# A change to a kernel

A Trainium2 kernel in Tile. Each change is traced through the code before it is run; then its result is given, and at the end why.

## The inputs

From the reference program:

~~~python
D_MODEL = 1024
BATCH = 1
SEQ = 256
DEPTH = 1
PLE_DIM = 256
EPS = 1e-6
GLA_HEADS = 4
GLA_DK = 64
GLA_DV = 128
GLA_LOWRANK = 16
GLA_TAU = 16.0
GLA_CHUNK = 64
DIFF_HEADS = 4
DIFF_DH = 64
DIFF_DV = 2 * DIFF_DH
ROPE_THETA = 500000.0
ROPE_DIM = DIFF_DH // 4
Q_BLOCK = 128
N_GROUPS = 4
EXPERTS_PER_GROUP = 8
N_EXPERTS = N_GROUPS * EXPERTS_PER_GROUP
TOP_K = 2
D_EXPERT = 256
SPLIT_SIZES = (
    GLA_HEADS * GLA_DK,
    GLA_HEADS * GLA_DK,
    GLA_HEADS * GLA_DV,
    GLA_HEADS * GLA_DV,
    GLA_LOWRANK,
    DIFF_HEADS * 2 * DIFF_DH,
    DIFF_HEADS * 2 * DIFF_DH,
    DIFF_HEADS * DIFF_DV,
    D_MODEL,
    D_MODEL,
)
D_IN = sum(SPLIT_SIZES)
kernel_name = "hybrid_gla_diffattn_hmoe_block"
~~~

The reference program's inputs, by name, type and shape:

~~~text
x: float32 [1, 256, 1024]
p: float32 [1, 1, 256, 256]
positions: int32 [1, 256]
attn_norm: float32 [1, 1024]
w_in: float32 [1, 1024, 5136]
w_a2: float32 [1, 16, 256]
b_a: float32 [1, 256]
gla_norm: float32 [1, 128]
lambda_q1: float32 [1, 64]
lambda_k1: float32 [1, 64]
lambda_q2: float32 [1, 64]
lambda_k2: float32 [1, 64]
diff_subln: float32 [1, 128]
w_branch_a: float32 [1, 512, 1024]
w_branch_b: float32 [1, 512, 1024]
w_out: float32 [1, 1024, 1024]
ffn_norm: float32 [1, 1024]
w_router_group: float32 [1, 1024, 4]
b_router_group: float32 [1, 4]
w_router_expert: float32 [1, 1024, 32]
b_router_expert: float32 [1, 32]
w_gate: float32 [1, 32, 1024, 256]
w_up: float32 [1, 32, 1024, 256]
w_down: float32 [1, 32, 256, 1024]
w_ple: float32 [1, 256, 1024]
ple_norm: float32 [1, 1024]
w_ple_gate: float32 [1, 1024, 1024]
final_norm: float32 [1024]
~~~

## The kernel

This version passes the check below. Parts that the changes do not touch are left out, as marked.

~~~python
from contextlib import ExitStack
import numpy as np
import concourse.bass as bass
import concourse.tile as tile
from concourse import mybir
from concourse.masks import make_identity
from concourse._compat import with_exitstack
F32 = mybir.dt.float32
F32R = mybir.dt.float32r
BF16 = mybir.dt.bfloat16
I32 = mybir.dt.int32
U32 = mybir.dt.uint32
AF = mybir.ActivationFunctionType
ALU = mybir.AluOpType
AX = mybir.AxisListType
PSUM = bass.MemoryType.PSUM
P = 128
T = 256
NT = T // P
D = 1024
KC = D // P
EPS = 1e-6
LAMBDA_INIT = 0.2
NEG = -3.0e38
NE = 32
CAP = 32
NQ = NE // 4
FE = 256
NSLOT = 22
NFREE = NSLOT - 11
EVERY = 3
LATE = 2
WARM = 4, 4, 2, 1, 2, 2, 2
LAG = 7
DUM1, DUM2, DUM3 = 2, 3, 0
C_GQK, C_GV, C_GR, C_AL = 0, 512, 1024, 1536
C_DQ, C_DK, C_DV, C_GA, C_GB = 1552, 2064, 2576, 3088, 4112
class Ordered:
    def __init__(self, tc, engine):
        self.tc, self.engine, self.on = tc, engine, True
    def __getattr__(self, name):
        def call(*args, **kwargs):
            ins = getattr(self.engine, name)(*args, **kwargs)
            return self.tc.keep_in_program_order(ins) if self.on else ins
        return call
@with_exitstack
# ... lines 47 to 52 left out
):
# ... lines 54 to 57 left out
    cst = ctx.enter_context(tc.tile_pool(name="cst", bufs=1))
    slots = ctx.enter_context(tc.tile_pool(name="slots", bufs=1))
    psa = ctx.enter_context(tc.tile_pool(name="psa", bufs=4, space=PSUM))
    psb = ctx.enter_context(tc.tile_pool(name="psb", bufs=4, space=PSUM))
    stage = ExitStack()
    wst = stage.enter_context(tc.tile_pool(name="wst", bufs=3))
    def slot(k, shape, dtype, name):
        return slots.tile([P] + shape, dtype, tag=f"S{k}", name=name)
    def acc_bank(name):
        return psa.tile([P, 512], F32, tag="pa", name=name)
    def bank(name):
        return psb.tile([P, 512], F32, tag="pb", name=name)
    V, A, E, Y, Q = (Ordered(tc, e) for e in (nc.vector, nc.scalar, nc.tensor, nc.sync, nc.gpsimd))
    def col(t, a):
        return a[:, t:t + 1]
    xh = cst.tile([P, NT, D], F32, name="xh")
# ... lines 74 to 83 left out
    rts = tmp[:, 512:1024].rearrange("p (i h n) -> p i h n", i=4, h=16)
    Y.dma_start(xh[:, 0, :], xs[0:P, :])
    Y.dma_start(av, attn_norm[0].rearrange("(k p) -> k p", p=P))
    Y.dma_start(xh[:, 1, :], xs[P:2 * P, :])
    Q.dma_start(posi, positions[0].rearrange("(t p) -> t p", p=P))
    wr = cst.tile([P, KC, 40], F32, name="wr")
    brt = cst.tile([P, 40], F32, name="brt")
    warm = cst.tile([P, 1], F32, name="warm")
# ... lines 92 to 97 left out
    ident = cst.tile([P, P], F32, name="ident")
    make_identity(nc, ident)
    halfpi = cst.tile([P, 1], F32, name="halfpi")
# ... lines 101 to 111 left out
    ind = cst.tile([P, 2], F32, name="ind")
# ... lines 113 to 118 left out
    cmask = cst.tile([P, P], F32, name="cmask")
    Q.memset(cmask, 0.0)
    Q.affine_select(cmask, cmask, pattern=[[-1, P]], compare_op=ALU.is_ge, fill=NEG, base=0, channel_multiplier=1)
    iota = cst.tile([P, NE], F32, name="iota")
    Q.iota(iota, pattern=[[1, NE]], base=0, channel_multiplier=0, allow_small_or_imprecise_dtypes=True)
    def rsqrt_steps(y, ss, scale):
        n = y.shape[-1]
        v = cst.tile([P, 8], F32, tag="rs_v", name="rs_v", bufs=2)[:, 0:n]
        a = cst.tile([P, 8], F32, tag="rs_a", name="rs_a", bufs=2)[:, 0:n]
        V.tensor_scalar(v, ss, scale, EPS, ALU.mult, ALU.add)
        yi = y.bitcast(I32)
        V.tensor_scalar(yi, v.bitcast(I32), 1, None, ALU.logical_shift_right)
        V.tensor_scalar(yi, yi, -1.0, float(0x5F3759DF), ALU.mult, ALU.add)
        V.tensor_scalar(v, v, -0.5, None, ALU.mult)
        for _ in range(3):
            yield 1
            if n == 1:
                V.scalar_tensor_tensor(a, y, v, y, ALU.mult, ALU.mult)
            else:
                V.tensor_tensor(a, y, y, ALU.mult)
                V.tensor_tensor(a, a, v, ALU.mult)
            V.scalar_tensor_tensor(y, a, 1.5, y, ALU.add, ALU.mult)
    def rsqrt(ss, n, scale, name):
        y = cst.tile([P, n], F32, tag=f"rs_{name}", name=f"{name}_y")
        for _ in rsqrt_steps(y, ss, scale):
            pass
        return y
# ... lines 146 to 148 left out
    for q in range(NQ):
        tiles += [("gu", q, k) for k in range(KC)] + [("d", q, j) for j in range(4) if q < NQ - LATE]
    for j in range(4):
        tiles += [("dq", NQ - LATE + c, j) for c in range(LATE)] + [("wg", 0, j)]
    wtiles = {}
    order = iter(range(len(tiles)))
    def slot_of(i):
        return ring[i] if i < len(ring) else ring2[(i - len(ring)) % len(ring2)]
    halves = []
    def refill(n=1, whole=True):
        for _ in range(n):
            i = next(order, None)
            if i is None:
                break
# ... lines 163 to 169 left out
            elif kind == "dq":
# ... lines 171 to 173 left out
                halves.extend((dst[:, 4 * e:4 * e + 4, :], src[:, 4 * e:4 * e + 4, :]) for e in range(2))
            else:
                wtiles[tiles[i]] = flat
                src = (w_down[4 * q + j] if kind == "d" else w_ple_gate[j * 256:(j + 1) * 256, :]).rearrange("(k p) n -> p k n", p=P)
                halves.extend([(flat, src)] if whole and kind == "d" else [(flat[:, k, :], src[:, k, :]) for k in range(2)])
        while whole and halves:
            Y.dma_start(*halves.pop(0))
    def split(hi, lo, src, gain):
        if gain is None:
            return (A.activation(hi, src, AF.Copy),
                    V.tensor_tensor(lo, src, hi.bitcast(F32), ALU.subtract))
        return (A.activation(hi, src, AF.Copy, scale=gain),
                V.scalar_tensor_tensor(lo, src, gain, hi.bitcast(F32), ALU.mult, ALU.subtract))
    xT = [slot(i, [KC, T], F32R, f"xT{i}") for i in range(2)]
    sinT = cst.tile([P, NT, 8], F32, name="sinT")
    cosT = cst.tile([P, NT, 8], F32, name="cosT")
    def wait(n):
        for _ in range(n):
            yield 1
    def small_loads():
        yield from wait(6)
        for dst, src in ((wa2, w_a2), (babc, b_a.to_broadcast([P, 256])), (vecs[0:8, :], ffn_norm[0].rearrange("(k p) -> k p", p=P)), (vecs[8:9, :], gla_norm), (vecs[9:10, :], diff_subln),
                         *((lams[:, j, :], l.to_broadcast([P, 64])) for j, l in enumerate((lambda_q1, lambda_k1, lambda_q2, lambda_k2)))):
            yield 1
            Y.dma_start(dst, src)
    def rope_steps():
# ... lines 200 to 207 left out
        MAGIC = 12582912.0
        Q.tensor_scalar(rnd, ang, float(np.float32(1.0 / (2 * np.pi))), MAGIC, ALU.mult, ALU.add)
        Q.tensor_scalar(rnd, rnd, MAGIC, None, ALU.subtract)
        c1 = 201.0 / 32.0
        c2 = 253.0 / 131072.0
        c3 = float(np.float32(2 * np.pi - c1 - c2))
        for c in (c1, c2, c3):
            Q.tensor_scalar(tmpa, rnd, -c, None, ALU.mult)
            Q.tensor_tensor(ang, ang, tmpa, ALU.add)
        Q.tensor_scalar(ang, ang, 3.1415925, -3.1415925, ALU.min, ALU.max)
        yield from wait(4)
# ... lines 219 to 226 left out
    def x_transposed():
        for q in range(2):
            for t in range(NT):
                xps[q, t] = bank(f"pxT{t}{q}")
                for j in range(4):
                    E.transpose(xps[q, t][:, j * P:(j + 1) * P], xh[:, t, (4 * q + j) * P:(4 * q + j + 1) * P], ident)
    def x_parts(k):
        q, j = k // 4, k % 4
        for t in range(NT):
            split(xT[0][:, k, t * P:(t + 1) * P], xT[1][:, k, t * P:(t + 1) * P], xps[q, t][:, j * P:(j + 1) * P], g_attn[:, k:k + 1])
    scr = cst.tile([P, P], BF16, name="scr")
    ssx = cst.tile([P, NT], F32, name="ssx")
    rstd = []
    ready = []
    def until(what):
        while what not in ready:
            yield 1
    def x_norm():
        yield from wait(4)
        for t in range(NT):
            yield 1
            A.activation(xsq, xh[:, t, :], AF.Square, accum_out=ssx[:, t:t + 1])
        rstd.append(cst.tile([P, NT], F32, name="rstd"))
        yield 1
        yield from rsqrt_steps(rstd[0], ssx, 1.0 / D)
        yield 1
        for t in range(NT):
            A.activation(gqk[t], gqk_acc[t], AF.Copy, scale=col(t, rstd[0]))
        ready.append("rstd")
    units, raws, parts, fill = [], {}, {}, list(range(NFREE))
    back, side = lanes = [[], []]
    def raw_load(i):
        if i < len(units) and i not in raws and i not in parts and i >= state["i"]:
            src, kc, n, name = units[i][0]
            raws[i] = wst.tile([P, kc, n], F32, tag="w_raw", name=f"{name}_r", bufs=4)
            Y.dma_start(raws[i], src.rearrange("(k p) n -> p k n", p=P))
    def part(i):
        if i < len(units) and i not in parts:
            src, kc, n, name = units[i][0]
            if i < KC:
                x_parts(i)
            parts[i] = [wst.tile([P, kc, n], F32R, tag=f"w_{c}", name=f"{name}_{c}") for c in "hl"]
            split(parts[i][0], parts[i][1], raws.pop(i), None)
    def step(n=1, lane=0):
        for _ in range(n):
            gens = lanes[lane]
            while gens:
                try:
                    waits[lane] = next(gens[0]) or 2
                    break
                except StopIteration:
                    gens.pop(0)
    def both(*gens):
        gens = list(gens)
        while gens:
            for g in list(gens):
                try:
                    next(g)
                except StopIteration:
                    gens.remove(g)
            yield 1
# ... lines 288 to 313 left out
    def mm3(acc, a, b, first, last):
        E.matmul(acc, a[0], b[0], start=first, stop=False)
        E.matmul(acc, a[1], b[0], start=False, stop=False)
        E.matmul(acc, a[0], b[1], start=False, stop=last)
    def stream(aT, nk, w, c0, name, done, mk=acc_bank):
        acc = []
        def emit(k):
            def f(ws):
                if k == 0:
                    acc.extend(mk(f"{name}_{t}") for t in range(NT))
                for t in range(NT):
                    mm3(acc[t], [a[:, k, t * P:(t + 1) * P] for a in aT], [w_[:, 0, :] for w_ in ws], k == 0, k == nk - 1)
            return f
        for k in range(nk):
            units.append(((w[k * P:(k + 1) * P, c0:c0 + 512], 1, 512, f"{name}_{k}"), emit(k),
                          (lambda: done(acc)) if k == nk - 1 else None))
    def proj(c0, dst, name, then=None):
        def done(acc):
            for t in range(NT):
                A.activation(dst[t], acc[t], AF.Copy, scale=col(t, rstd[0]))
            if then is not None:
                back.append(then())
        stream(xT, KC, w_in, c0, name, done)
# ... lines 337 to 348 left out
    gains = cst.tile([P, 10], F32, name="gains")
    g_ffn, g_gla = gains[:, 0:8], gains[:, 8:9]
    g_diff = cst.tile([P, 1], F32, name="g_diff")
    nlam = cst.tile([P, 1], F32, name="nlam")
    def small_steps():
        pv = bank("pv2")
        E.transpose(pv[:, 0:10], vecs, ident[0:10, 0:10])
        V.tensor_copy(gains, pv[:, 0:10])
        V.tensor_scalar(g_diff, gains[:, 9:10], 1.0 - LAMBDA_INIT, None, ALU.mult)
        V.tensor_tensor(lams[:, 0::2, :], lams[:, 0::2, :], lams[:, 1::2, :], ALU.mult)
        V.tensor_reduce(lsum, lams[:, 0::2, :], AX.X, ALU.add)
        yield 1
        A.activation(lsum, lsum, AF.Exp)
        V.tensor_tensor(nlam, lsum[:, 1:2], lsum[:, 0:1], ALU.subtract)
        V.tensor_scalar(nlam, nlam, LAMBDA_INIT, None, ALU.subtract)
        yield 1
# ... lines 365 to 367 left out
    def forget(k0):
        def f(ws):
            if k0 == 0:
                pal.append(acc_bank("pal"))
            for k in range(k0, k0 + 4):
                mm3(pal[0][:, 0:T], [w[:, k - k0, :] for w in ws], [a[:, k, :] for a in xT], k == 0, k == KC - 1)
            if k0:
                V.tensor_copy(alT, pal[0][0:16, 0:T])
        return f
    def log_gate():
        yield from until("rstd")
        for t in range(NT):
            pl = bank(f"pl{t}")
            E.matmul(pl[:, 0:256], alT[:, t * P:(t + 1) * P], wa2, start=True, stop=True)
            V.scalar_tensor_tensor(xl[:, t, :], pl[:, 0:256], col(t, rstd[0]), babc, ALU.mult, ALU.add)
        A.activation(la, xl, AF.Abs)
        A.activation(la, la, AF.Exp, scale=-1.0)
# ... lines 385 to 389 left out
    for k0 in range(0, KC, 4):
        units.append(((w_in[k0 * P:(k0 + 4) * P, C_AL:C_AL + P], 4, P, f"w_al{k0}"), forget(k0),
                      (lambda: side.append(log_gate())) if k0 else None))
    gla = slot(3, [2048], F32, "gla")
    sts = gla[:, 0:1536].rearrange("p (i h j v) -> p i h j v", i=3, h=2, j=2)
# ... lines 395 to 398 left out
    decT = cst.tile([P, 2, 2 * NT], F32, name="decT")
# ... lines 400 to 403 left out
    ssa = cst.tile([P, NT, 4], F32, name="ssa")
    def gla_steps():
        yield from until("la")
        for t in range(NT):
# ... lines 408 to 435 left out
            yield 1
            for c in range(2 if t < NT - 1 else 1):
                rc = slice(64 * c, 64 * c + 64)
                pu = bank(f"pu{t}{c}")
# ... lines 440 to 443 left out
                for j in range(2):
                    r = slice(64 * j, 64 * j + 64)
                    for hp in range(2):
                        src = pu[r, hp * P:(hp + 1) * P]
                        if states[-1] is None:
                            V.tensor_copy(st[r, hp, j, :], src)
                        else:
                            V.scalar_tensor_tensor(st[r, hp, j, :], states[-1][r, hp, j, :],
                                                           decT[r, hp, 2 * t + c:2 * t + c + 1], src, ALU.mult, ALU.add)
                states.append(st)
            yield
        for t in range(NT):
            po = bank(f"po{t}")
            cs = [c for c in range(2) if states[2 * t + c] is not None]
            def intra(h, c=None):
                r = slice(0, P) if c is None else slice(64 * c, 64 * c + 64)
                E.matmul(po[r, h * P:(h + 1) * P], attT[t][:, h, r], gv[t][:, h * P:(h + 1) * P], start=h == 0,
                                 stop=h == 3 and c not in cs)
# ... lines 462 to 469 left out
            for h in range(4):
                A.activation(scr, po[:, h * P:(h + 1) * P], AF.Square, accum_out=ssa[:, t, h:h + 1])
            V.tensor_copy(oa[t].rearrange("p h v -> p (h v)"), po)
            yield 1
# ... lines 474 to 479 left out
    ssb = cst.tile([P, NT, 4], F32, name="ssb")
    def rotate():
        for t in range(NT):
# ... lines 483 to 491 left out
            Q.tensor_tensor(x1, rt[0], rt[1], ALU.subtract)
            Q.tensor_tensor(x2, rt[2], rt[3], ALU.add)
        return diff_steps()
    def diff_steps():
# ... lines 496 to 507 left out
        mx = cst.tile([P, NT, 8], F32, name="mx")
        sm = cst.tile([P, NT, 8], F32, name="sm")
        def scores(t):
            nk, s = t + 1, ss[t]
            per = 512 // (nk * P)
            for g in range(8 // per):
# ... lines 514 to 521 left out
                if nk > 1:
                    A.activation(sl[:, :, 0:(nk - 1) * P], pv3[:, :, 0:(nk - 1) * P], AF.Copy)
                V.tensor_tensor(sl[:, :, (nk - 1) * P:], pv3[:, :, (nk - 1) * P:], cmask.unsqueeze(1).to_broadcast([P, per, P]), ALU.add)
                V.tensor_reduce(mx[:, t, g * per:(g + 1) * per], sl, AX.X, ALU.max)
                V.tensor_scalar(mx[:, t, g * per:(g + 1) * per], mx[:, t, g * per:(g + 1) * per], -0.125, None, ALU.mult)
                yield 1
        def exps(t):
            for hc in range(8):
                A.activation(ss[t][:, hc, :], ss[t][:, hc, :], AF.Exp, scale=0.125, bias=mx[:, t, hc:hc + 1], accum_out=sm[:, t, hc:hc + 1])
                if hc % 2:
                    yield 1
        def weights(t):
            s = ss[t]
            V.reciprocal(sm[:, t], sm[:, t])
            V.tensor_scalar(sm[:, t, 4:8], sm[:, t, 4:8], nlam, None, ALU.mult)
            for h in range(4):
                V.tensor_scalar(s[:, 4 + h, :], s[:, 4 + h, :], sm[:, t, 4 + h:5 + h], None, ALU.mult)
                V.scalar_tensor_tensor(s[:, h, :], s[:, h, :], sm[:, t, h:h + 1], s[:, 4 + h, :], ALU.mult, ALU.add)
                yield 1
        def outputs(t):
# ... lines 542 to 555 left out
            for h in range(4):
                A.activation(scr, po[:, h * P:(h + 1) * P], AF.Square, accum_out=ssb[:, t, h:h + 1])
                if h == 1:
                    yield 1
# ... lines 560 to 573 left out
    def gate_r(acc):
        for t in range(NT):
            A.activation(sr[t], acc[t], AF.Copy, scale=col(t, rstd[0]))
        back.append(head_steps(1))
    def gate_ab(b, n):
        def done(acc):
            if b == n == 0:
                sgr.append(slot(7, [NT, 512], F32, "sgr"))
                A.activation(sgr[0], dvs[:, 2:4, :], AF.Sigmoid)
                side.append(head_steps(0))
            for t in range(NT):
                A.activation(sg[t][:, b, n * 512:(n + 1) * 512], acc[t], AF.Sigmoid, scale=col(t, rstd[0]))
        return done
    oTs, sgr = {}, []
    def head_steps(b):
        o, ss = ((oa, ssa), (ob, ssb))[b]
        r = cst.tile([P, 4 * NT], F32, name=f"ro{b}")
# ... lines 591 to 626 left out
    def branch(b, n):
        def done(acc):
            for t in range(NT):
                sl = sg[t][:, b, n * 512:(n + 1) * 512]
                V.tensor_tensor(sl, acc[t], sl, ALU.mult)
            if b == 1:
                back.append(merge_steps(n))
        return done
    def merge_steps(n):
        if n == 0:
            mT.extend(slot(i, [KC, T], F32R, f"mT{i}") for i in range(2))
        for t in range(NT):
            sl = sg[t][:, 0, n * 512:(n + 1) * 512]
            V.tensor_tensor(sl, sl, sg[t][:, 1, n * 512:(n + 1) * 512], ALU.add)
        yield 3
        for t in range(NT):
# ... lines 643 to 655 left out
    def out_unit(k, n):
        def f(ws):
            if k == 0 and n == 0:
                accw.extend([acc_bank(f"wo{m}_{t}") for m in range(2)] for t in range(NT))
            if k == KC - 1 and n == 0:
                accw.append(ws)
                return
            ms = [(n, ws)] if k < KC - 1 else [(0, accw.pop()), (1, ws)]
            for t in range(NT):
                for m, w in ms:
                    mm3(accw[t][m], [a[:, k, t * P:(t + 1) * P] for a in mT], [w_[:, 0, :] for w_ in w], k == 0, k == KC - 1)
        return f
    for k in range(KC):
        for n in range(2):
            units.append(((w_out[k * P:(k + 1) * P, n * 512:(n + 1) * 512], 1, 512, f"wo{n}_{k}"), out_unit(k, n),
                          (lambda: fill.extend(range(2))) if (k, n) == (1, 1) else None))
    run(len(units))
    while back:
        step()
    ss2 = cst.tile([P, NT, 2], F32, name="ss2")
    ph1 = {}
    def h1_half(t, n):
        sl = xh[:, t, n * 512:(n + 1) * 512]
        V.tensor_tensor(sl, accw[t][n], sl, ALU.add)
        ph1[t, n] = bank(f"ph1T{t}{n}")
        for j in range(4):
            k = 4 * n + j
            E.transpose(ph1[t, n][:, j * P:(j + 1) * P], xh[:, t, k * P:(k + 1) * P], ident)
    def h1_square(t, n):
        A.activation(accw[t][n], xh[:, t, n * 512:(n + 1) * 512], AF.Square, scale=1.0 / 32, accum_out=ss2[:, t, n:n + 1])
    for t in range(NT):
        for n in range(2):
# ... lines 688 to 694 left out
    wk = ctx.enter_context(tc.tile_pool(name="wk", bufs=1))
    scr = wk.tile([P, D], BF16, name="scr2")
    def xg_tile(name):
        return wk.tile([P, KC, P], F32, tag="xg", name=name)
    def ys_tile(name):
        return wk.tile([P, D], F32, tag="ys", name=name)
    onesb = wk.tile([P, P], BF16, name="onesb")
    Q.memset(onesb, 1.0)
    trib = wk.tile([P, P], BF16, name="trib")
    Q.affine_select(trib, onesb, pattern=[[1, P]], compare_op=ALU.is_ge, fill=0.0, base=0, channel_multiplier=-1)
    def transposed(dst, t, name):
        for q in range(2):
            pt = bank(f"{name}{t}{q}")
            for j in range(4):
                k = 4 * q + j
                E.transpose(pt[:, j * P:(j + 1) * P], xh[:, t, k * P:(k + 1) * P], ident)
            V.tensor_tensor(dst[:, 4 * q:4 * q + 4, :], pt.rearrange("p (k t) -> p k t", k=4),
                                    g_ffn[:, 4 * q:4 * q + 4].unsqueeze(2).to_broadcast([P, 4, P]), ALU.mult)
    lg = wk.tile([P, NT, 40], F32, name="lg")
    Mb = wk.tile([P, NT, NE], BF16, name="Mb")
    comb = wk.tile([P, NT, NE], F32, name="comb")
    rk = wk.tile([P, NT, NE], F32, name="rk")
    h1T = [xg_tile("h1T0"), ys_tile("h1T1").rearrange("p (k s) -> p k s", k=KC)]
    prs = [acc_bank(f"pr{t}") for t in range(NT)]
    rstd2 = wk.tile([P, NT], F32, name="rstd2")
    mhalf = wk.tile([P, 1], F32, name="mhalf")
    Q.memset(mhalf, -0.5)
    def inv_root(y, ms):
        V.scalar_tensor_tensor(y, ms[:, 0:1], EPS, ms[:, 1:2], ALU.add, ALU.add)
        Q.tensor_tensor(y, y, mhalf, ALU.pow)
    for t in range(NT):
# ... lines 726 to 730 left out
        V.tensor_copy(h1v[:, 512:1024], ph1[t, 1])
        inv_root(col(t, rstd2), ss2[:, t, :])
        for k in range(KC):
            E.matmul(prs[t][:, 0:40], h1T[t][:, k, :], wr[:, k, :], start=k == 0, stop=k == KC - 1)
    def sm(shape, name, dt=F32):
        return wk.tile([P] + shape, dt, name=f"r_{name}")
# ... lines 737 to 741 left out
    def one_hot(q, t):
        if q not in dfs:
            dfs[q] = wk.tile([P, NT, 4, CAP], F32, tag="df", name=f"df{q}")
            pqs[q] = wk.tile([P, NT, 4 * CAP], F32, tag="pq", name=f"pq{q}")
        df = dfs[q][:, t]
        yield V.tensor_tensor(df, rk[:, t, 4 * q:4 * q + 4].unsqueeze(2).to_broadcast([P, 4, CAP]),
                              iota[:, 0:CAP].unsqueeze(1).to_broadcast([P, 4, CAP]), ALU.subtract)
        yield V.tensor_scalar(pqs[q][:, t, :], df.rearrange("p e s -> p (e s)"), 1.0, col(t, rstd2), ALU.is_equal, ALU.mult)
    def gather(q, t):
        if q not in pgs:
            pgs[q] = [bank(f"pxg{q}{kk}") for kk in range(2)]
        for kk in range(2):
            for j in range(4):
                k = 4 * kk + j
                E.matmul(pgs[q][kk][:, j * P:(j + 1) * P], xh[:, t, k * P:(k + 1) * P], pqs[q][:, t, :],
                         start=t == 0 and j == 0, stop=t == NT - 1 and j == 3)
                yield 1
    def route(t):
        yield V.scalar_tensor_tensor(lg[:, t, :], prs[t][:, 0:40], col(t, rstd2), brt, ALU.mult, ALU.add)
        yield V.max(g8[:, t, :], lg[:, t, 0:8])
        yield V.max_index(gi8[:, t, :], g8[:, t, :], lg[:, t, 0:8])
        yield V.tensor_tensor(pen[:, t, :], iota[:, 0:4], gi8[:, t, 0:1].to_broadcast([P, 4]), ALU.not_equal)
        yield V.scalar_tensor_tensor(em[:, t, :].rearrange("p (g j) -> p g j", g=4), pen[:, t, :].unsqueeze(2).to_broadcast([P, 4, 8]),
                                     NEG, lg[:, t, 8:40].rearrange("p (g j) -> p g j", g=4), ALU.mult, ALU.add)
        yield V.max(e8[:, t, :], em[:, t, :])
        yield V.max_index(ei8[:, t, :], e8[:, t, :], em[:, t, :])
        yield V.tensor_tensor(oh[:, t], iota.unsqueeze(1).to_broadcast([P, 2, NE]), ei8[:, t, 0:2].unsqueeze(2).to_broadcast([P, 2, NE]),
                              ALU.is_equal)
        yield V.tensor_tensor(Mb[:, t, :], oh[:, t, 0, :], oh[:, t, 1, :], ALU.add)
        sl = pk[:, t * NE:(t + 1) * NE]
        for u in range(t):
# ... lines 773 to 781 left out
    def keep_warm(n):
        idle = bank("idle") if n else None
        for _ in range(n):
            E.matmul(idle[:, 0:P], ident, ident, start=True, stop=True)
# ... lines 786 to 793 left out
    def late():
# ... lines 795 to 798 left out
        for t in range(NT):
            A.activation(gex, lg[:, t, 0:8], AF.Exp, bias=ngm[:, t, :], accum_out=gp[:, t:t + 1])
            A.activation(pe[:, t, :], e8[:, t, 0:2], AF.Exp, bias=nem[:, t, :], accum_out=pw[:, t:t + 1])
        V.tensor_tensor(pw, pw, gp, ALU.mult)
        V.reciprocal(pw, pw)
        V.tensor_tensor(pe, pe, pw.unsqueeze(2).to_broadcast([P, NT, 2]), ALU.mult)
        V.tensor_tensor(oh, oh, pe.unsqueeze(3).to_broadcast([P, NT, 2, NE]), ALU.mult)
        V.tensor_tensor(comb, oh[:, :, 0, :], oh[:, :, 1, :], ALU.add)
    def counts():
        pc = bank("pc")
        for t in range(NT):
            E.matmul(pc[:, 0:NE], onesb, Mb[:, t, :], start=t == 0, stop=t == NT - 1)
        cmax = wk.tile([P, 1], F32, name="cmax")
        over = wk.tile([P, 1], I32, name="over")
        V.tensor_reduce(cmax, pc[:, 0:NE], AX.X, ALU.max)
        V.tensor_scalar(over, cmax, CAP + 0.5, None, ALU.is_gt)
        return over
    def overflow():
        flag = nc.values_load(counts()[0:1, 0:1], min_val=0, max_val=1)
        with tc.If(flag > 0):
            cw = wk.tile([P, NT, NE], F32, name="ov_cw")
# ... lines 820 to 823 left out
            pb4 = [bank(f"ov_p{i}") for i in range(4)]
            wt2 = scr.bitcast(F32)
            hT = wk.tile([P, 4, P], F32, tag="hT", name="ov_hT").rearrange("p (f t) s -> p f (t s)", f=2)
            hh = wk.tile([P, FE], F32, tag="hs", name="ov_h")
# ... lines 828 to 849 left out
    def ple_steps():
        pin_s, rows = slot(ring[15], [4, 512], F32, "pin"), slot(ring[16], [2, D], F32, "rows")
        pin = pin_s[:, 0, :].rearrange("p (t n) -> p t n", t=NT)
        pT = pin_s[:, 1, :].rearrange("p (k t) -> p k t", k=2)
        wpl, ple = slot(ring[17], [2, D], F32, "wpl"), slot(ring[18], [NT, D], F32, "ple")
        Y.dma_start(pin, p[0, 0].rearrange("(t p) n -> p t n", p=P))
        norms = [pin_s[32 * i:32 * i + 1, 2:4, :] for i in range(2)]
        Y.dma_start(norms[0].rearrange("p a b -> p (a b)"), ple_norm)
        Y.dma_start(norms[1].rearrange("p a b -> p (a b)"), final_norm.unsqueeze(0))
        Y.dma_start(wpl, w_ple.rearrange("(k p) n -> p k n", p=P))
        one = wk.tile([64, P], F32, name="one")
        Q.memset(one, 1.0)
        yield
        pt = bank("ppT")
        for t in range(NT):
            for k in range(2):
                E.transpose(pt[:, k * T + t * P:k * T + (t + 1) * P], pin[:, t, k * P:(k + 1) * P], ident)
        V.tensor_copy(pT.rearrange("p k t -> p (k t)"), pt)
        yield
        for i in range(2):
            for n in range(2):
                pr = bank(f"prow{i}{n}")
                E.matmul(pr, one[32 * i:32 * i + 1, :], norms[i][:, n, :], start=True, stop=True)
                V.tensor_copy(rows[:, i, n * 512:(n + 1) * 512], pr)
            yield
        sse = wk.tile([P, NT, 2], F32, name="sse")
        for t in range(NT):
            for n in range(2):
                pe = bank(f"ple{t}{n}")
                for k in range(2):
                    E.matmul(pe, pT[:, k, t * P:(t + 1) * P], wpl[:, k, n * 512:(n + 1) * 512], start=k == 0, stop=k == 1)
                A.activation(scr[:, 0:512], pe, AF.Square, accum_out=sse[:, t, n:n + 1])
                V.tensor_copy(ple[:, t, n * 512:(n + 1) * 512], pe)
            yield
        V.tensor_tensor(sse[:, :, 0:1], sse[:, :, 0:1], sse[:, :, 1:2], ALU.add)
        rse = rsqrt(sse[:, :, 0:1].rearrange("p t o -> p (t o)"), NT, 1.0 / D, "re")
        for t in range(NT):
            V.scalar_tensor_tensor(ple[:, t, :], ple[:, t, :], col(t, rse), rows[:, 0, :], ALU.mult, ALU.mult)
        kept.extend([rows, ple])
    yp = []
    own = ple_steps()
    hTs, oTs_, wsl = {}, {}, {}
    def experts_in(q):
        pw = wk.tile([P, NT, 4, CAP], F32, tag="pw", name=f"pw{q}")
        if q:
            for t in range(NT):
                for steps in (one_hot(q, t), gather(q, t)):
                    for _ in steps:
                        pass
        df = dfs[q]
        xg = xg_tile(f"xg{q}")
        for kk in range(0, KC, 4):
            V.tensor_tensor(xg[:, kk:kk + 4, :], pgs[q][kk // 4].rearrange("p (k s) -> p k s", k=4),
                                    g_ffn[:, kk:kk + 4].unsqueeze(2).to_broadcast([P, 4, P]), ALU.mult)
        if q == 0:
            V.on = A.on = E.on = Q.on = False
            late()
        for t in range(NT):
            V.scalar_tensor_tensor(pw[:, t], df[:, t], 1.0, comb[:, t, 4 * q:4 * q + 4].unsqueeze(2).to_broadcast([P, 4, CAP]),
                                           ALU.is_equal, ALU.mult)
        ph = bank(f"ph{q}")
        for k in range(KC):
            wt = wtiles.pop(("gu", q, k))
            for j in range(4):
                E.matmul(ph[32 * j:32 * j + 32, :], xg[:, k, 32 * j:32 * j + 32], wt[:, j, :],
                                 start=k == 0, stop=k == KC - 1)
            if not (q == 1 and 3 <= k <= 6):
                refill()
            elif k == 6:
                next(own)
            if q == NQ - 1 and k >= 5:
                E.on = True
                keep_warm(WARM[k - 5])
        hs = wk.tile([P, 256], F32, tag="hs", name=f"hs{q}")
        if q == NQ - 1:
            A.on = True
        late_one = q >= NQ - LATE
        pt = bank(f"phT{q}")
        if late_one:
            pws = bank(f"pws{q}")
            for t in range(NT):
                E.matmul(pws[:, 0:1], pw[:, t].rearrange("p e s -> p (e s)"), one1, start=t == 0, stop=t == NT - 1)
            V.tensor_copy(wsl[q], pws[:, 0:1])
            V.tensor_scalar(pqs[q], df.rearrange("p t e s -> p t (e s)"), 1.0, None, ALU.is_equal)
            for t in range(NT):
                E.transpose(pws[:, 256 + t * P:256 + (t + 1) * P], pqs[q][:, t, :], ident)
            V.tensor_copy(oTs_[q].rearrange("p a b -> p (a b)"), pws[:, 256:512])
        A.activation(hs, ph[:, 0:256], AF.Silu)
        if q == NQ - 1:
            A.activation(warm, warm, AF.Sigmoid)
        if late_one:
            V.scalar_tensor_tensor(hs, hs, wsl[q], ph[:, 256:512], ALU.mult, ALU.mult)
        else:
            V.tensor_tensor(hs, hs, ph[:, 256:512], ALU.mult)
            for t in range(NT):
                E.transpose(pt[:, 256 + t * P:256 + (t + 1) * P], pw[:, t].rearrange("p e s -> p (e s)"), ident)
        for f in range(2):
            E.transpose(pt[:, f * P:(f + 1) * P], hs[:, f * P:(f + 1) * P], ident)
        if late_one:
            V.tensor_copy(hTs[q].rearrange("p a b -> p (a b)"), pt[:, 0:256])
            if q == NQ - 1:
                keep_warm(WARM[3])
        else:
            hTs[q] = wk.tile([P, 4, P], F32, tag="hT", name=f"hT{q}")
            V.tensor_copy(hTs[q].rearrange("p a b -> p (a b)"), pt)
    for q in range(NQ - LATE):
        experts_in(q)
        hT = hTs[q]
        py = [bank(f"py{q}{n}") for n in range(2)]
        wd = [wtiles.pop(("d", q, j)) for j in range(4)]
        for n in range(2):
            for f in range(2):
                for j in range(4):
                    E.matmul(py[n][32 * j:32 * j + 32, :], hT[:, f, 32 * j:32 * j + 32],
                                     wd[j][:, f, n * 512:(n + 1) * 512],
                                     start=f == 0, stop=f == 1)
        refill(4)
        ys = ys_tile(f"ys{q}")
        A.activation(ys[:, 0:512], py[0], AF.Copy)
        V.tensor_copy(ys[:, 512:1024], py[1])
        if q == 0:
            yp.extend([acc_bank(f"y{t}{n}") for n in range(2)] for t in range(NT))
        for t in range(NT):
            for n in range(2):
                E.matmul(yp[t][n], hT[:, 2 + t, :], ys[:, n * 512:(n + 1) * 512], start=q == 0, stop=q == NQ - LATE - 1)
        if q == 0:
            overflow()
        if q == 3:
            back.append(own)
        step(2)
    while back:
        step()
    rows, ple = kept
    one1 = wk.tile([P, 1], F32, name="one1")
    Q.memset(one1, 1.0)
    last_h, last_o = ys_tile("hT_last"), wk.tile([P, 4, P], F32R, tag="hT", name="oT_last")
    for c in range(LATE):
        q = NQ - LATE + c
        hTs[q] = last_h[:, c * 256:(c + 1) * 256].rearrange("p (a s) -> p a s", a=2)
        oTs_[q] = last_o[:, 2 * c:2 * c + 2, :]
        wsl[q] = wk.tile([P, 1], F32, name=f"wsl{q}")
    for q in range(NQ - LATE, NQ):
        experts_in(q)
    for t in range(NT):
        for n in range(2):
            sl = xh[:, t, n * 512:(n + 1) * 512]
            V.tensor_tensor(sl, yp[t][n], sl, ALU.add)
    V.on = A.on = E.on = Q.on = True
    h2T = [slot((ring[15], ring[17])[c], [KC, T], F32R, f"h2T{c}") for c in range(2)]
    first = tiles.index(("gu", NQ - 1, 6))
    ysb = wk.tile([P, 2, 2, 256], F32R, tag="xg", name="ys_last")
    pg, wgs = {}, {}
    def outs_of(c, i):
        return [ysb[:, (LATE * i + c) % 2, j, :] for j in range(2)]
    def down(c, i):
        q = NQ - LATE + c
        wt, py = wtiles.pop(("dq", q, i)), bank(f"pyq{c}{i}")
        for f in range(2):
            for e in range(4):
                E.matmul(py[32 * e:32 * e + 32, 0:256], hTs[q][:, f, 32 * e:32 * e + 32], wt[:, 2 * e + f, :],
                         start=f == 0, stop=f == 1)
        split(*outs_of(c, i), py[:, 0:256], None)
    def scatter(c, i):
        if c == 0:
            pzs[i] = bank(f"pz{i}")
        for t in range(NT):
            for j, y in enumerate(outs_of(c, i)):
                E.matmul(pzs[i][:, t * 256:(t + 1) * 256], oTs_[NQ - LATE + c][:, t, :], y,
                         start=c == t == j == 0, stop=c == LATE - 1 and t == j == 1)
        if c == LATE - 1:
            sl = xh[:, :, i * 256:(i + 1) * 256]
            V.tensor_tensor(sl, pzs[i].rearrange("p (t n) -> p t n", t=NT), sl, ALU.add)
    def wg_parts(i):
        raw = wtiles.pop(("wg", 0, i))
        wgs[i] = [slot(slot_of(first + 2 * i + c), [2, D], F32R, f"wg{i}{c}") for c in range(2)]
        for k in range(2):
            A.activation(wgs[i][0][:, k, :], raw[:, k, :], AF.Copy)
        return [lambda k=k: V.tensor_tensor(wgs[i][1][:, k, :], raw[:, k, :], wgs[i][0][:, k, :].bitcast(F32), ALU.subtract)
                for k in range(2)]
    def turn(i):
        pt = bank(f"ph2T{i}")
        for j in range(2):
            for t in range(NT):
                E.transpose(pt[:, j * T + t * P:j * T + (t + 1) * P], xh[:, t, (2 * i + j) * P:(2 * i + j + 1) * P], ident)
        los = wg_parts(i)
        los[0]()
        split(*[h[:, 2 * i:2 * i + 2, :].rearrange("p k t -> p (k t)") for h in h2T], pt, None)
        los[1]()
    def gate(i, k, c, t, n):
        if (t, n) not in pg:
            pg[t, n] = acc_bank(f"pg{t}{n}")
        E.matmul(pg[t, n], h2T[c == 1][:, 2 * i + k, t * P:(t + 1) * P], wgs[i][c == 2][:, k, n * 512:(n + 1) * 512],
                 start=i == k == c == 0, stop=i == 3 and k == 1 and c == 2)
    pzs = {}
    for c in range(LATE):
        down(c, 0)
        keep_warm(WARM[4 + c])
        scatter(c, 0)
    turn(0)
    for i in range(3):
        g = [(i, k, c, t, n) for c in range(3) for k in range(2) for t in range(NT) for n in range(2)]
        order = (((6, lambda: down(0, i + 1)), (6, lambda: scatter(0, i + 1)), (2, lambda: down(1, i + 1)),
                  (4, lambda: scatter(1, i + 1)), (4, lambda: turn(i + 1)), (2, None)) if LATE == 2 else
                 ((3, lambda: down(0, i + 1)), (4, lambda: scatter(0, i + 1)), (1, lambda: down(1, i + 1)),
                  (4, lambda: scatter(1, i + 1)), (0, lambda: down(2, i + 1)), (4, lambda: scatter(2, i + 1)),
                  (4, lambda: turn(i + 1)), (4, None)))
        for count, then in order:
            for _ in range(count):
                gate(*g.pop(0))
            if then:
                then()
    sgs = slot(slot_of(first + 9), [NT, D], F32, "sgs")
    sso = wk.tile([P, NT, 3], F32, name="sso")
    ro = [wk.tile([P, 1], F32, name=f"ro_{t}") for t in range(NT)]
    pieces = [(0, 0, 512, 0), (0, 512, 1024, 1), (1, 0, 512, 0), (1, 512, 768, 1), (1, 768, 1024, 2)]
    def sig(t, a, b, j):
        A.activation(sgs[:, t, a:b], pg[t, a // 512][:, a % 512:a % 512 + b - a], AF.Sigmoid)
    def mul(t, a, b, j):
        V.tensor_tensor(sgs[:, t, a:b], sgs[:, t, a:b], ple[:, t, a:b], ALU.mult)
    def add(t, a, b, j):
        V.tensor_tensor(xh[:, t, a:b], xh[:, t, a:b], sgs[:, t, a:b], ALU.add)
    def square(t, a, b, j):
        A.activation(scr[:, 0:b - a], xh[:, t, a:b], AF.Square, scale=1.0 / 32, accum_out=sso[:, t, j:j + 1])
    def normed(t, n):
        cs = slice(n * 512, (n + 1) * 512)
        Q.tensor_tensor(sgs[:, t, cs], xh[:, t, cs], rows[:, 1, cs], ALU.mult)
    def scaled(t, n):
        sl = sgs[:, t, n * 512:(n + 1) * 512]
        A.activation(sl, sl, AF.Copy, scale=ro[t])
        A.dma_start(outs[t * P:(t + 1) * P, n * 512:(n + 1) * 512], sl)
    def finished(t, n):
        sl = xh[:, t, n * 512:(n + 1) * 512]
        V.scalar_tensor_tensor(sl, sl, ro[t], rows[:, 1, n * 512:(n + 1) * 512], ALU.mult, ALU.mult)
        Y.dma_start(outs[t * P:(t + 1) * P, n * 512:(n + 1) * 512], sl)
    for t in range(NT):
        for n in range(2):
            for c, k in ((0, 0), (0, 1), (1, 0), (1, 1), (2, 0), (2, 1)):
                gate(3, k, c, t, n)
    b00, b01, b10, h0, h1 = pieces
    for f, p_ in ((sig, b00), (mul, b00), (add, b00), (sig, b01), (mul, b01), (add, b01), (square, b00), (sig, b10), (mul, b10),
                  (square, b01), (sig, h0), (sig, h1), (add, b10), (mul, h0), (square, b10), (mul, h1), (add, h0), (square, h0),
                  (add, h1), (square, h1)):
        if (f, p_) == (add, b10):
            inv_root(ro[0], sso[:, 0, 0:2])
        if (f, p_) == (square, h1):
            finished(0, 0)
            V.tensor_tensor(sso[:, 1, 0:1], sso[:, 1, 0:1], sso[:, 1, 1:2], ALU.add)
        f(*p_)
        if f is add and p_ in (b01, b10):
            normed(p_[0], p_[1] // 512)
    scaled(0, 1)
    inv_root(ro[1], sso[:, 1, 0:3:2])
    scaled(1, 0)
    finished(1, 1)
_INS = ['x', 'p', 'positions', 'attn_norm', 'w_in', 'w_a2', 'b_a', 'gla_norm', 'lambda_q1', 'lambda_k1',
        'lambda_q2', 'lambda_k2', 'diff_subln', 'w_branch_a', 'w_branch_b', 'w_out', 'ffn_norm',
        'w_router_group', 'b_router_group', 'w_router_expert', 'b_router_expert', 'w_gate', 'w_up', 'w_down',
        'w_ple', 'ple_norm', 'w_ple_gate', 'final_norm']
_OUTS = [((1, 256, 1024), 'float32')]
def kernel(**inputs):
    import numpy as _np
    import concourse.bacc as _bacc
    import concourse.tile as _tile
    from concourse import mybir as _mybir
    from concourse.bass_utils import run_bass_kernel_spmd as _run
    nc = _bacc.Bacc("TRN2", target_bir_lowering=False, num_devices=1)
    arrays, args = {}, []
    for name in _INS:
        a = _np.ascontiguousarray(inputs[name])
        arrays[f"in_{name}_dram"] = a
        args.append(nc.dram_tensor(f"in_{name}_dram", a.shape, _mybir.dt.from_np(a.dtype), kind="ExternalInput").ap())
    for i, (shape, dtype) in enumerate(_OUTS):
        dt = _mybir.dt.from_np(_np.dtype(dtype))
        args.append(nc.dram_tensor(f"out_{i}_dram", shape, dt, kind="ExternalOutput").ap())
    with _tile.TileContext(nc) as tc:
        kernel_body(tc, *args)
    r = _run(nc, [arrays], core_ids=[0])
    got = tuple(r.results[0][f"out_{i}_dram"] for i in range(len(_OUTS)))
    return got[0]
~~~

## The check

Each version is built for the chip and then run in the instruction-level simulator with its race detector on. The run must end, and the outputs must be finite and agree with the reference within bounds. A version can fail by a data race, a semaphore race, a deadlock, NaN or inf, wrong values, a read of memory that it has not written, or a refusal by the build. The simulator fills memory that was never written with NaN and refuses most reads of bytes that still belong to an earlier tile. Tile gives a tile its slot at its first write; tiles of one tag take their slots in the order in which the code first writes them, while other ready work may be reordered; a deadlock over slots is found when the kernel is built.

## Change 1, to the kernel above

~~~diff
--- before.py
+++ after.py
@@ -1048,11 +1048,8 @@
     turn(0)
     for i in range(3):
         g = [(i, k, c, t, n) for c in range(3) for k in range(2) for t in range(NT) for n in range(2)]
-        order = (((6, lambda: down(0, i + 1)), (6, lambda: scatter(0, i + 1)), (2, lambda: down(1, i + 1)),
-                  (4, lambda: scatter(1, i + 1)), (4, lambda: turn(i + 1)), (2, None)) if LATE == 2 else
-                 ((3, lambda: down(0, i + 1)), (4, lambda: scatter(0, i + 1)), (1, lambda: down(1, i + 1)),
-                  (4, lambda: scatter(1, i + 1)), (0, lambda: down(2, i + 1)), (4, lambda: scatter(2, i + 1)),
-                  (4, lambda: turn(i + 1)), (4, None)))
+        order = ((3, lambda: down(0, i + 1)), (5, lambda: scatter(0, i + 1)), (2, lambda: down(1, i + 1)),
+                 (5, lambda: scatter(1, i + 1)), (5, lambda: turn(i + 1)), (4, None))
         for count, then in order:
             for _ in range(count):
                 gate(*g.pop(0))
@@ -1070,6 +1067,9 @@
         V.tensor_tensor(xh[:, t, a:b], xh[:, t, a:b], sgs[:, t, a:b], ALU.add)
     def square(t, a, b, j):
         A.activation(scr[:, 0:b - a], xh[:, t, a:b], AF.Square, scale=1.0 / 32, accum_out=sso[:, t, j:j + 1])
+    def square_v(t, a, b, j):
+        V.scalar_tensor_tensor(scr[:, 512:512 + b - a], xh[:, t, a:b], 1.0 / D, xh[:, t, a:b], ALU.mult, ALU.mult,
+                               accum_out=sso[:, t, j:j + 1])
     def normed(t, n):
         cs = slice(n * 512, (n + 1) * 512)
         Q.tensor_tensor(sgs[:, t, cs], xh[:, t, cs], rows[:, 1, cs], ALU.mult)
@@ -1081,24 +1081,24 @@
         sl = xh[:, t, n * 512:(n + 1) * 512]
         V.scalar_tensor_tensor(sl, sl, ro[t], rows[:, 1, n * 512:(n + 1) * 512], ALU.mult, ALU.mult)
         Y.dma_start(outs[t * P:(t + 1) * P, n * 512:(n + 1) * 512], sl)
-    for t in range(NT):
-        for n in range(2):
-            for c, k in ((0, 0), (0, 1), (1, 0), (1, 1), (2, 0), (2, 1)):
-                gate(3, k, c, t, n)
+    for banks in (((0, 0), (0, 1)), ((1, 0),), ((1, 1),)):
+        for c in range(3):
+            for t, n in banks:
+                for k in range(2):
+                    gate(3, k, c, t, n)
     b00, b01, b10, h0, h1 = pieces
     for f, p_ in ((sig, b00), (mul, b00), (add, b00), (sig, b01), (mul, b01), (add, b01), (square, b00), (sig, b10), (mul, b10),
                   (square, b01), (sig, h0), (sig, h1), (add, b10), (mul, h0), (square, b10), (mul, h1), (add, h0), (square, h0),
-                  (add, h1), (square, h1)):
-        if (f, p_) == (add, b10):
-            inv_root(ro[0], sso[:, 0, 0:2])
-        if (f, p_) == (square, h1):
-            finished(0, 0)
-            V.tensor_tensor(sso[:, 1, 0:1], sso[:, 1, 0:1], sso[:, 1, 1:2], ALU.add)
+                  (add, h1), (square_v, h1)):
         f(*p_)
         if f is add and p_ in (b01, b10):
             normed(p_[0], p_[1] // 512)
+        if (f, p_) == (mul, b10):
+            inv_root(ro[0], sso[:, 0, 0:2])
+    V.tensor_tensor(sso[:, 1, 0:1], sso[:, 1, 0:1], sso[:, 1, 1:2], ALU.add)
+    inv_root(ro[1], sso[:, 1, 0:3:2])
     scaled(0, 1)
-    inv_root(ro[1], sso[:, 1, 0:3:2])
+    finished(0, 0)
     scaled(1, 0)
     finished(1, 1)
 _INS = ['x', 'p', 'positions', 'attn_norm', 'w_in', 'w_a2', 'b_a', 'gla_norm', 'lambda_q1', 'lambda_k1',
~~~

### Trace

1. The diff, hunk by hunk.
 - Hunk 1 replaces the conditional `order` by one six-entry tuple. It touches the `gate` list `g`, the `pg` banks (tag `pa`), and the points where `down`, `scatter` and `turn` (tag `pb`, `ysb`, `wgs`, `h2T`) fall among the gates.
 - Hunk 2 adds `square_v`: a VectorE write of `scr[:, 512:512 + b - a]` with `accum_out=sso[:, t, j:j + 1]`.
 - Hunk 3a regroups the last 24 gates (i = 3) by bank: (0,0) with (0,1), then (1,0), then (1,1).
 - Hunk 3b uses `square_v` for `h1`, moves `inv_root(ro[0], ...)` behind `(mul, b10)`, moves the `sso[:, 1]` sum and `inv_root(ro[1], ...)` behind the loop, and moves `finished(0, 0)` behind `scaled(0, 1)`.

2. Hunk 1, counts. `g` holds 3·2·2·2 = 24 tuples. The new counts are 3+5+2+5+5+4 = 24, so `g.pop(0)` neither runs dry nor leaves a gate behind. `LATE = 2`, so dropping the other branch loses nothing. The final entry is `(4, None)`, and `if then:` skips it.

3. Hunk 1, positions. For i = 0 the first three gates are (c0,k0) on banks (0,0), (0,1), (1,0). Then comes `down(0, 1)`, and the fourth gate opens (1,1). Does the later opening disturb tag `pa`? The four `yp` banks were read by `V.tensor_tensor(sl, yp[t][n], sl, ALU.add)` before `turn(0)`, and `down` takes its bank from tag `pb`. The order of first writes inside each tag is therefore unchanged.
 For i = 1, `down(0, 2)` writes `ysb[:, 0]` after `scatter(0, 1)` has been issued, because `(LATE * i + c) % 2` is c. The scatter/down alternation is as before.
 `turn(i + 1)` now falls after 20 gates rather than 22, with four readers of `wgs[i]` behind it. `wgs` indices `first + 2 * i + c` run over eight consecutive entries for i = 0..3, and `wgs[i + 1]` is a different pair of entries from the one those four gates read. `ring` and `ring2` are in left-out lines. The deferred gates read `wgs[i]` and `h2T[:, 2i..2i+1]`, while `turn` writes `2i+2..2i+3`, so the data do not overlap.

4. Hunk 3a, flags. `start=i == k == c == 0` is false for i = 3, so these matmuls add to groups opened at i = 0. `stop` is true for k = 1, c = 2. For bank (0,0) the new sequence is c0k0, c0k1, c1k0, c1k1, c2k0, c2k1. The last one carries `stop`, and the same holds for (0,1), (1,0) and (1,1). Each bank receives the same six products as before. The four accumulators are separate 2 KiB tiles, and the Trainium skill's PSUM page gives a zero region as one bank times the written quadrants, so interleaving (0,0) with (0,1) cannot clear the other's bits. The regrouping closes.

5. Hunk 2, operands. For `h1 = (1, 768, 1024, 2)` the output is `scr[:, 512:768]`, inside the [P, 1024] BF16 tile `scr2`. ScalarE's `square` writes at most `scr[:, 0:512]`, so the two ranges are disjoint. Both tensor inputs are the same `xh` slice in SBUF, starting at partition 0, so they share a quadrant. The accumulator is a float32 column, not a bf16 one.
 The factor `1.0 / D` = 1/1024 equals the square of the old `scale=1.0 / 32`. Whether the builder accepts `accum_out` on `scalar_tensor_tensor` is shown by no printed call; the Trainium skill does not say for this instruction by name. Some doubt about the build stays here, without a line that makes it a refusal.

6. Hunk 3b, the `t = 1` statistics. `b10` writes `sso[:, 1, 0]`, `h0` writes column 1 and `h1` writes column 2. All three are emitted inside the loop. The sum of columns 0 and 1 and then `inv_root(ro[1], sso[:, 1, 0:3:2])` follow the loop. `0:3:2` gives columns 0 and 2, so `ms[:, 0:1]` and `ms[:, 1:2]` are the sum and the last piece. This part has its writers in front.

7. Hunk 3b, the `t = 0` statistics. `inv_root` reads both columns: `V.scalar_tensor_tensor(y, ms[:, 0:1], EPS, ms[:, 1:2], ALU.add, ALU.add)`. With `sso[:, 0, 0:2]` these are columns j = 0 and j = 1 of t = 0. Their writers are `(square, b00)` with `b00 = (0, 0, 512, 0)` and `(square, b01)` with `b01 = (0, 512, 1024, 1)`.
 The loop by trip, as printed: 1 sig b00, 2 mul b00, 3 add b00, 4 sig b01, 5 mul b01, 6 add b01, 7 square b00, 8 sig b10, 9 mul b10, 10 square b01, 11 sig h0, 12 sig h1, 13 add b10, and so on.
 The old test fired before trip 13, with trips 7 and 10 both emitted. The new test `if (f, p_) == (mul, b10):` fires after `f(*p_)` of trip 9. At that point only column 0 has been written.

8. Does anything else fill `sso[:, 0, 1]` before trip 10? `sso = wk.tile([P, NT, 3], F32, name="sso")` is created just above, no memset follows, and its only writers are `square`, `square_v` and the t = 1 sum. None of them touches t = 0, j = 1 before trip 10.

9. Could scheduling place trip 10 ahead of the read? Dependencies are taken from the order of the code: the VectorE read comes first, so the later ScalarE accumulator write becomes a write after read and waits for it. With `V.on` and `A.on` true the two queues also keep their own order. No schedule gives the read the value of `square b01`.

10. What the read meets. Trip 7 is the first write of `sso`, so the tile holds a slot and the read is not of an unplaced tile. The other column's bytes are either untouched, hence NaN, or belong to a tile that occupied that space earlier. The `wst` pool sits on `stage`, which is probably closed in left-out lines, so either is possible. In both cases the instruction reads bytes that this tile never wrote. If only the NaN surfaced, it would pass through `Q.tensor_tensor(y, y, mhalf, ALU.pow)` into `ro[0]` and then into rows 0..127 through `scaled(0, 1)` and `finished(0, 0)`.

11. The remaining move. `finished(0, 0)` now follows `scaled(0, 1)`. It reads `xh[:, 0, 0:512]`, `ro[0]` and `rows`. All readers of that `xh` slice (`square b00`) come earlier, and `normed(0, 1)` uses columns 512 to 1023. Nothing new arises there.

12. Weighing. The gate regroupings, the new `scr` range and the t = 1 sums hold. The `accum_out` form on VectorE is a possible refusal at build, not shown by any line. The read of `sso[:, 0, 1]` at trip 9, before its only writer at trip 10, is certain on every schedule. The forecast is a failure as a read of never-written memory, with NaN in the output as the less likely label.

Verdict before the run: it reads memory that it has not written, or goes out of bounds (chance of passing: 3 in 100).

### Result

The version read memory that it had not written, or went out of bounds.

~~~text
RuntimeError: Attempt to read data for sbuf tensor sso_3731 (id: 610) accessed memory that's potentially conflicting with
  - wo0_7_l_2111 (line 268, id: 414)
~~~

## Trying a fix

Step 7 found the fault, and step 10 foresaw both forms of the read. The tensor `sso_3731` is `sso`, whose column `[:, 0, 1]` is unwritten; `wo0_7_l_2111` is the old `w_l` tile of unit `wo0_7`. The repair must supply `square` of `b01` first.

~~~diff
--- before.py
+++ after.py
@@ -1094,5 +1094,5 @@
         if f is add and p_ in (b01, b10):
             normed(p_[0], p_[1] // 512)
-        if (f, p_) == (mul, b10):
+        if (f, p_) == (square, b01):
             inv_root(ro[0], sso[:, 0, 0:2])
     V.tensor_tensor(sso[:, 1, 0:1], sso[:, 1, 0:1], sso[:, 1, 1:2], ALU.add)
~~~

`inv_root(ro[0], ...)` now follows trips 7 and 10, the writers of both columns it reads, and still precedes `scaled(0, 1)` and `finished(0, 0)`. `square` of `b01` needs only the `add` of trip 6, so the VectorE wait closes no cycle. The build got past `square_v`. What remains is whether its `accum_out` holds the sum over `h1`, which a run has not yet shown, as the first fault stopped the run. Chance of passing: 92 in 100.

The patched version passed the check.

The run confirms the cure: `inv_root(ro[0], ...)` follows both squares. It was not run on a chip. The forecast's "needs only the `add` of trip 6" is false: `square` of `b01` also queues on ScalarE behind `(sig, b10)`, hence behind bank (1,0)'s gates. Given up is the early emission of this call; trips 10 to 12 hold no VectorE work, so VectorE's order is unchanged. No hunk was proven alone.

## Why change 1 failed

The rule that decides the case is the checker's, stated under "The check": most reads of bytes that still belong to an earlier tile are refused, this VectorE read among them. Program order makes this certain, since a writer emitted after a reader can only wait for it. Before the change the call stood in front of `(add, b10)`, entry 13, with both squares already emitted. By the code a chip would be harmed as well: stale bytes would replace the second half of the mean square in `ro[0]`, which scales rows 0 to 127 of the output.

The trace in hindsight. Step 7 decided it, by numbering the tuple and setting the read against its writers. Steps 8 and 9 hold: no other writer of that column, and no schedule that puts the write first. Step 1 misplaces one move, without effect on the result: `inv_root(ro[1], ...)` already stood behind the loop, after `scaled(0, 1)`, and the change only put it in front of that call. Step 10 left two cases open; the message settles it as an earlier tile, a weight tile, and the guess there that `stage` is closed in left-out lines agrees with it. The doubt of step 5 about the build was settled by the failing run, which reached the simulator; the patched version passes with `square_v` kept. Step 3 rested in part on the left-out `ring` lines; the patched version keeps the new gate order too.

To carry over. When a change moves a reduction's reader inside a list of emitted steps, number the entries and check that every column the reader spans has its writer at an earlier entry.
